# A change to a kernel

A Trainium2 kernel in Tile. Each change is traced through the code before it is run; then its result is given, and at the end why.

## The inputs

From the reference program:

~~~python
D_MODEL = 1024
BATCH = 1
SEQ = 2048
DEPTH = 1
DEC_BATCH = 8
DEC_SEQ = 1
PAST_LEN = 16384
PAGE_SIZE = 128
N_META = 16
POOL_WIDTH = D_MODEL // 2
POOL_WINDOWS = (2, 4, 8, 16)
POOL_GROUPS = len(POOL_WINDOWS)
POOL_GROUP_IN = POOL_WIDTH // POOL_GROUPS
POOL_GROUP_OUT = D_MODEL // POOL_GROUPS
POOL_HIST = max(POOL_WINDOWS) - 1
SSM_WIDTH = D_MODEL // 2
SSM_GROUP_CH = 16
SSM_GROUPS = SSM_WIDTH // SSM_GROUP_CH
SSM_STATE = 64
D_FF = 2816
CONV_W = 3
RMS_EPS = 1e-6
DT_MIN = 1e-3
DT_MAX = 1e-1
IN_COLS = POOL_WIDTH + SSM_WIDTH + 2 * D_MODEL
kernel_name = "hybrid_pool_s5_convffn_decode_step"
_first_inputs = setup_inputs
_narrow_inputs = setup_inputs
~~~

The reference program's inputs, by name, type and shape:

~~~text
x_prompt: float32 [1, 2048, 1024]
x_sample: float32 [8, 1, 1024]
state_pool: float32 [1, 8, 15, 512]
state_ssm_re: float32 [1, 8, 32, 64]
state_ssm_im: float32 [1, 8, 32, 64]
state_conv: float32 [1, 8, 2, 2816]
meta_tokens: float32 [16, 1024]
norm1_g: float32 [1, 1024]
w_in: float32 [1, 1024, 3072]
pool_w: float32 [1, 4, 128, 256]
pool_scale: float32 [1, 1024]
ssm_A_re: float32 [1, 32, 64]
ssm_A_im: float32 [1, 32, 64]
ssm_log_dt: float32 [1, 32]
ssm_B_re: float32 [1, 32, 64, 16]
ssm_B_im: float32 [1, 32, 64, 16]
ssm_C_re: float32 [1, 32, 16, 64]
ssm_C_im: float32 [1, 32, 16, 64]
ssm_D: float32 [1, 512]
w_glu: float32 [1, 512, 2048]
w_out: float32 [1, 1024, 1024]
norm2_g: float32 [1, 1024]
w_up: float32 [1, 1024, 5632]
conv_w: float32 [1, 3, 2816]
conv_b: float32 [1, 2816]
w_down: float32 [1, 2816, 1024]
norm_f_g: float32 [1024]
~~~

## The kernel

This version passes the check below. Parts that the changes do not touch are left out, as marked.

~~~python
import math
from contextlib import ExitStack
import concourse.bass as bass
import concourse.tile as tile
from concourse import mybir
from concourse.masks import make_identity
from concourse._compat import with_exitstack
F32 = mybir.dt.float32
F32R = mybir.dt.float32r
BF16 = mybir.dt.bfloat16
I32 = mybir.dt.int32
AF = mybir.ActivationFunctionType
ALU = mybir.AluOpType
MUL, ADD, SUB, MAX = ALU.mult, ALU.add, ALU.subtract, ALU.max
PSUM = bass.MemoryType.PSUM
DRAM = bass.MemoryType.DRAM
P = 128
D = 1024
KT = 8
DFF = 2816
NF = 22
NMETA = 16
NS = 8
EPS = 1e-6
G = 32
TC = 8
NCH = 258
UC = 16 + NCH
YC = 8 + NCH
MAGIC = 12582912.0
PIECES = [(0, 280), (280, 664), (664, 1048), (1048, 1432), (1432, 1816), (1816, 2072)]
PARTS = [(0, 1), (2, 3, 4, 5)]
SKIP = 14
NG = 2072 - SKIP
GP_PIECES = [(0, 266), (266, 650), (650, 1034), (1034, 1418), (1418, 1802), (1802, 2058)]
NH = 344
NSB = 3
NU = 2 * NH * NSB
NT = 1024
WIN = (2, 4, 8, 16)
def _bits(x, n):
    m, e = math.frexp(x)
    return math.ldexp(round(math.ldexp(m, n)), e - n)
# ... lines 44 to 50 left out
def hybrid_kernel(ctx, tc, x_prompt, x_sample, state_pool, state_re, state_im, state_conv, meta,
                  norm1_g, w_in, pool_w, pool_scale, A_re, A_im, log_dt, B_re, B_im, C_re, C_im,
                  ssm_D, w_glu, w_out, norm2_g, w_up, conv_w, conv_b, w_down, norm_f_g,
                  y_p, y_s, pool_p, re_p, im_p, conv_p, pool_s, re_s, im_s, conv_s,
                  dbg=None, stop=None):
    nc = tc.nc
    V, S, T, GP = nc.vector, nc.scalar, nc.tensor, nc.gpsimd
    dma, gdma = nc.sync.dma_start, nc.gpsimd.dma_start
    dbg = dbg or {}
    x_prompt, state_pool, state_conv = x_prompt[0], state_pool[0], state_conv[0]
    x_sample = x_sample.rearrange("b o d -> (b o) d")
    w_in, w_glu, w_out, w_up, w_down = w_in[0], w_glu[0], w_out[0], w_up[0], w_down[0]
    pool_w = pool_w[0]
    def pool(name, bufs=1, space=None, side=None):
        kw = dict(name=name, bufs=bufs)
        if space is not None:
            kw["space"] = space
        if side is not None:
            kw["side"] = side
        if space is not DRAM:
            kw["reuse_waits"] = "tile"
        return tc.tile_pool(**kw)
# ... lines 73 to 77 left out
    def bank(tag, name):
        return psum.tile([P, 512], F32, tag=tag, name=name, bufs=4)
    U1 = dram.tile([512, TC, UC], F32, name="U1")
    Y1 = dram.tile([512, TC, YC], F32, name="Y1")
    UP = dram.tile([512, 16 + 2064], F32, name="UP")
    PD = dram.tile([D, NG], F32, name="PD")
    GS = dram.tile([D, NG], F32, name="GS")
    TZ = dram.tile([G, P, P], F32, name="TZ")
    MG = [dram.tile([D, b - a], F32, name=f"MG{j}") for j, (a, b) in enumerate(GP_PIECES)]
    X2D = dram.tile([NG, D], F32, name="X2D")
    H2 = dram.tile([D, NU], F32, name="H2")
    SD = [dram.tile([DFF // 2, n, NT], F32, name=f"SD{i}") for i, n in enumerate((2, 2, 3))]
    ident = const.tile([P, P], F32, name="ident")
    make_identity(nc, ident)
    stT = const.tile([P, NS, 2, NF], F32, name="stT")
    colv = const.tile([P, 112], F32, name="colv")
    c_scale, c_cb, c_cw = 16, 24, 46
    warm = const.tile([P, 1], F32, name="warm")
    S.activation(warm, ident[:, 0:1], AF.Square)
    def col(i):
        return colv[:, i:i + 1]
    def split(raw, hi, lo, eng=None):
        S.copy(hi, raw)
        return (eng or V).tensor_tensor(lo, raw, hi.bitcast(F32), op=SUB)
    def load_w(srcs, name):
        raw = wpool.tile([P, 1024], F32, tag="raw", name=f"raw_{name}", bufs=2)
        hi = wpool.tile([P, 1024], F32R, tag="whi", name=f"whi_{name}", bufs=3)
        lo = wpool.tile([P, 1024], F32R, tag="wlo", name=f"wlo_{name}", bufs=3)
        n = 0
        for a, k, src in srcs:
            c = src.shape[-1]
            dst = raw[:, 0:k * (1024 // k)].rearrange("p (k c) -> p k c", k=k)[:, :, a:a + c]
            dma(dst, src)
        split(raw, hi, lo)
        return hi, lo
    def mm3(ps, wh, wl, xh, xl, start, stop):
        T.matmul(ps, wh, xh, start=start, stop=False)
        T.matmul(ps, wh, xl, start=False, stop=False)
        T.matmul(ps, wl, xh, start=False, stop=stop)
    def rest_parts(x, src, r):
        S.copy(x[:, :, 0:r], src)
        V.tensor_tensor(x[:, :, 32:32 + r], src, x[:, :, 0:r].bitcast(F32), op=SUB)
    def rest_products(ps, x, wh, wl, start, stop):
        if not stop:
            T.matmul(ps[0:64, :], x, wh, start=start, stop=False)
        T.matmul(ps[0:32, :], x[:, 0:32], wl, start=False, stop=False)
        if stop:
            T.matmul(ps[0:64, :], x, wh, start=False, stop=True)
    def rest_add(pl, x, ps, r, name):
        t = pl.tile([32, 512], F32, tag="rest", name=f"rest_{name}", bufs=1)[0:r]
        S.copy(t, ps[32:32 + r, :])
        V.tensor_tensor(x, ps[0:r, :], x, op=ADD)
        V.tensor_tensor(x, t, x, op=ADD)
    def rsqrt(pl, out, ss, n, name):
        v = pl.tile([P, 8], F32, tag="rs_v", name=f"rv_{name}", bufs=2)[:, :n]
        h = pl.tile([P, 8], F32, tag="rs_h", name=f"rh_{name}", bufs=2)[:, :n]
        t = pl.tile([P, 8], F32, tag="rs_t", name=f"rt_{name}", bufs=2)[:, :n]
        iy = pl.tile([P, 8], I32, tag="rs_i", name=f"ri_{name}", bufs=2)[:, :n]
# ... lines 136 to 144 left out
    def transpose_split(src, m, hi, lo, off, name):
        for q in range(2):
            ps = bank("B", f"ptr_{name}_{q}")
            v = ps.rearrange("p (k c) -> p k c", k=4)
            for k in range(4):
                kt = 4 * q + k
                T.transpose(v[:, k, 0:m], src[0:m, kt * P:(kt + 1) * P], ident[0:m, 0:m])
            dst = hi[:, 4 * q:4 * q + 4, off:off + m]
            S.copy(dst, v[:, :, 0:m])
            V.tensor_tensor(lo[:, 4 * q:4 * q + 4, off:off + m], v[:, :, 0:m], dst.bitcast(F32), op=SUB)
# ... lines 155 to 160 left out
    for j, (a, b) in enumerate(PIECES):
        hp = h0pool if j in PARTS[0] else h1pool
        hT.append((hp.tile([P, KT, b - a], F32R, name=f"hTh{j}"), hp.tile([P, KT, b - a], F32R, name=f"hTl{j}")))
    usp = evac.tile([P, 4, NS], F32, name="usp")
    ssum = evac.tile([P, 4, NS], F32, name="ssum")
    psamp = evac.tile([16, 512], F32, name="psamp")
    xctx = ExitStack()
    xpool = xctx.enter_context(pool("xpool", side="right"))
    g1B = xpool.tile([P, D], F32, name="g1B")
    def norm_piece(j):
# ... lines 171 to 179 left out
        ss = xpool.tile([P, 4], F32, tag="ss", name=f"ss_{j}", bufs=2)
        rs = xpool.tile([P, 4], F32, tag="rs", name=f"rs_{j}", bufs=2)
# ... lines 182 to 184 left out
        for i, (o, m, p0) in enumerate(tiles):
            xt = xpool.tile([P, D], F32, tag="xt", name=f"xt_{j}_{i}", bufs=4)
# ... lines 187 to 192 left out
            junk = xpool.tile([P, D], BF16, tag="junk", name=f"junk_{j}_{i}", bufs=1)
# ... lines 194 to 204 left out
    def proj(ps, w, j, skip=0):
        hi, lo = w
        xh, xl = hT[j]
        n = PIECES[j][1] - PIECES[j][0] - skip
        for kt in range(KT):
            mm3(ps[:, 0:n], hi[:, kt * P:(kt + 1) * P], lo[:, kt * P:(kt + 1) * P],
                xh[:, kt, skip:], xl[:, kt, skip:], kt == 0, kt == KT - 1)
    def w_in_tile(m, name):
        return load_w([(0, KT, w_in[:, m * P:(m + 1) * P].rearrange("(k p) c -> p k c", p=P))], name)
    def u_ssm(m, j, w):
# ... lines 215 to 218 left out
        us = evac.tile([P, TC * 50], F32, tag="ev", name=f"us_{m}_{j}", bufs=3)
# ... lines 220 to 235 left out
    def u_pool(m, j, w):
# ... lines 237 to 240 left out
        up = evac.tile([P, TC * 50], F32, tag="ev", name=f"up_{m}_{j}", bufs=3)
# ... lines 242 to 263 left out
    vrow = xpool.tile([P, P], F32, tag="sr", name="vrow", bufs=2)
    for r0, n, ap in ((0, 8, norm1_g), (8, 8, norm2_g), (16, 8, pool_scale), (24, NF, conv_b), (46, 3 * NF, conv_w)):
        src = ap.rearrange("o (k p) -> (o k) p", p=P) if ap is not conv_w else ap[0].rearrange("w (k p) -> (w k) p", p=P)
        dma(vrow[r0:r0 + n, 0:P], src)
    pt = bank("B", "pt_c")
# ... lines 269 to 282 left out
    for r0 in range(0, 352, P):
        n = min(P, 352 - r0)
        sr = xpool.tile([P, P], F32, tag="sr", name=f"sr_{r0}", bufs=2)
# ... lines 286 to 289 left out
    st = xpool.tile([120, 512], F32, name="st")
# ... lines 291 to 309 left out
    def pool_d(g, j):
# ... lines 311 to 314 left out
        ut = gpool.tile([P, 400], F32, tag="ut", name=f"ut_{g}_{j}_{len(hT)}", bufs=2)
# ... lines 316 to 318 left out
        while step < w:
            nxt = gpool.tile([P, 400], F32, tag=f"s{step % 3}", name=f"s_{g}_{j}_{step}", bufs=1)
# ... lines 321 to 324 left out
        d = gpool.tile([P, 384], F32, tag="d", name=f"d_{g}_{j}", bufs=1)
        dh = gpool.tile([P, 384], F32R, tag="dh", name=f"dh_{g}_{j}", bufs=2)
        dl = gpool.tile([P, 384], F32R, tag="dl", name=f"dl_{g}_{j}", bufs=2)
# ... lines 328 to 336 left out
    def gate_pool(g, part):
        pr = gpool.tile([P, 256], F32, tag="pwr", name=f"pwr_{g}_{part}", bufs=1)
        ph = gpool.tile([P, 256], F32R, tag="pwh", name=f"pwh_{g}_{part}", bufs=2)
        pl = gpool.tile([P, 256], F32R, tag="pwl", name=f"pwl_{g}_{part}", bufs=2)
# ... lines 341 to 343 left out
        for j in PARTS[part]:
# ... lines 345 to 347 left out
            for i in range(2):
# ... lines 349 to 353 left out
                sg = evac.tile([P, TC * 50], F32, tag="ev", name=f"sg_{m}_{j}", bufs=3)
# ... lines 355 to 359 left out
    def gate_ssm(m, part):
        w = w_in_tile(16 + m, f"gs{part}_{m}")
        for j in PARTS[part]:
# ... lines 363 to 367 left out
            sg = evac.tile([P, TC * 50], F32, tag="ev", name=f"gs_{m}_{j}", bufs=3)
# ... lines 369 to 373 left out
    X = sset.tile([P, G, 9], F32, name="X")
    Y = sset.tile([P, G, 9], F32, name="Y")
    X2 = sset.tile([P, G, 8], F32, name="X2")
    Y2 = sset.tile([P, G, 8], F32, name="Y2")
    TCt = sset.tile([P, G, 33], F32, name="TCt")
    TSt = sset.tile([P, G, 33], F32, name="TSt")
    R8 = sset.tile([P, G], F32, name="R8")
    HZ = sset.tile([P, 2 * P], F32, name="HZ")
    AH = sset.tile([P, 2 * P], F32, name="AH")
    DI = sset.tile([16, G, 16], F32, name="DI")
    FC = sset.tile([P, G], F32, name="FC")
    SM = sset.tile([P, NS, G], F32, name="SM")
    def ssm_setup():
        tctx = ExitStack()
        tp = tctx.enter_context(pool("tset", side="right"))
        H = 64
        def t32(name):
            return tp.tile([P, G], F32, name=name)
        arow = tp.tile([G, 256], F32, name="arow")
# ... lines 393 to 403 left out
        ei = tp.tile([P, G], I32, name="ei")
        def exp(out, x):
            V.tensor_scalar(x, x, 88.0, -87.0, op0=ALU.min, op1=MAX)
            V.tensor_scalar(ek, x, 1.0 / math.log(2.0), MAGIC, op0=MUL, op1=ADD)
            V.tensor_scalar(ek, ek, MAGIC, None, op0=SUB)
            V.scalar_tensor_tensor(er, ek, -LN2H, x, op0=MUL, op1=ADD)
            V.scalar_tensor_tensor(er, ek, -LN2L, er, op0=MUL, op1=ADD)
            V.tensor_scalar(ep, er, 1.0 / 5040, None, op0=MUL)
            for f in (720, 120, 24, 6, 2, 1):
                V.scalar_tensor_tensor(ep, ep, 1.0 / f, er, op0=ADD, op1=MUL)
            V.tensor_scalar(ek, ek, 127.0, 8388608.0, op0=ADD, op1=MUL)
            V.tensor_copy(ei, ek)
            V.scalar_tensor_tensor(out, ep, 1.0, ei.bitcast(F32), op0=ADD, op1=MUL)
        dt, th, mg = t32("dt"), t32("th"), t32("mg")
        exp(dt, ld)
        V.tensor_tensor(th, li, dt, op=MUL)
        V.tensor_tensor(er, lr, dt, op=MUL)
        ex = t32("ex")
        V.tensor_copy(ex, er)
        exp(mg, ex)
        R = tp.tile([P, G, 9], F32, name="R")
# ... lines 425 to 430 left out
        thr = tp.tile([P, G], F32R, name="thr")
# ... lines 432 to 435 left out
        def frac(x, tmp):
            V.tensor_scalar(tmp, x, MAGIC, None, op0=ADD)
            V.tensor_scalar(tmp, tmp, MAGIC, None, op0=SUB)
            V.tensor_tensor(x, x, tmp, op=SUB)
# ... lines 440 to 453 left out
        mul = tp.tile([P, 42], F32, name="mul")
# ... lines 455 to 460 left out
        hpi = tp.tile([P, 1], F32, name="hpi")
        GP.memset(hpi, math.pi / 2)
        for g0 in range(0, G, 8):
            gs = slice(g0, g0 + 8)
            ta = tp.tile([P, 8, 42], F32, tag="ta", name=f"ta_{g0}")
            tb = tp.tile([P, 8, 42], F32, tag="tb", name=f"tb_{g0}")
            td = tp.tile([P, 8, 42], F32, tag="td", name=f"td_{g0}")
# ... lines 468 to 503 left out
        cr = tp.tile([P, G, 8], F32, tag="ta", name="cr")
        ci = tp.tile([P, G, 8], F32, tag="tb", name="ci")
        ct = tp.tile([P, G, 8], F32, tag="td", name="ct")
# ... lines 507 to 518 left out
        xt_ = tp.tile([P, G, 9], F32, name="xt_")
# ... lines 520 to 523 left out
        hs = tp.tile([P, 2 * P], F32, name="hs")
        for c in range(2):
            rows = slice(c * P, (c + 1) * P)
            h = tp.tile([P, 256], F32, tag="h", name=f"h_{c}")
# ... lines 528 to 538 left out
        def bg(x):
            return x.rearrange("p (b g) -> p b g", b=NS)
# ... lines 541 to 543 left out
        dB = tp.tile([16, 512], F32, name="dB")
# ... lines 545 to 551 left out
        for _ in gate_ssm(m, 0):
            pass
    for g in range(4):
        for _ in gate_pool(g, 0):
# ... lines 556 to 558 left out
    BA = wk.tile([P, G, 16], F32, name="BA")
    BB = wk.tile([P, G, 16], F32, name="BB")
    CA = wk.tile([P, G, 16], F32, name="CA")
    CB = wk.tile([P, G, 16], F32, name="CB")
# ... lines 563 to 565 left out
    for dst, src in ((CA, C_re), (CB, C_im)):
        for q in range(4):
            cr_ = wk.tile([P, UC], F32, tag="u", name=f"crow_{dst.name}_{q}", bufs=3)[:, 0:P]
# ... lines 569 to 574 left out
    def wt(g, shape, tag, bufs=1):
        return wk.tile(shape, F32, tag=tag, name=f"{tag}_{g}", bufs=bufs)
    def outer(g, dst, ca, xa, cb, xb, n, op):
        t = wk.tile([P, 16, 9], F32, tag="t1", name=f"t1_{g}_{dst.name}", bufs=2)[:, :, 0:n]
        GP.tensor_tensor(dst, ca[:, g, :, None].to_broadcast([P, 16, n]), xa[:, None, :].to_broadcast([P, 16, n]), op=MUL)
        GP.tensor_tensor(t, cb[:, g, :, None].to_broadcast([P, 16, n]), xb[:, None, :].to_broadcast([P, 16, n]), op=MUL)
        GP.tensor_tensor(dst, dst, t, op=op)
    def ssm_matrices(g):
        e = wt(g, [P, 16, 9], "e", 3)
        f = wt(g, [P, 16, 8], "f", 2)
        outer(g, f, BA, X2[:, g, :], BB, Y2[:, g, :], 8, ADD)
        outer(g, e, CA, X[:, g, :], CB, Y[:, g, :], 9, ADD)
        held[g] = dict(e=e, f=f)
# ... lines 588 to 637 left out
        def turned(dst, x):
            V.tensor_tensor(dst[0:64], x[64:P], si[64:P], op=MUL)
            V.tensor_tensor(dst[64:P], x[0:64], si[0:64], op=MUL)
# ... lines 641 to 652 left out
    def ssm_outputs(g):
        h = held.pop(g)
        py = bank("B", f"pyo_{g}")
        T.matmul(py[:, 0:YC], h["tp"].rearrange("k p t -> k (p t)"), h["u"][:, 8:UC], start=True, stop=False)
        T.matmul(py[:, 0:YC], h["kc"].rearrange("k p t -> k (p t)"), h["gc"][:, 0:YC], start=False, stop=True)
        yo = wt(g, [P, YC], "yo", 2)
        S.copy(yo, py[:, 0:YC])
        nc.scalar.dma_start(Y1[16 * g:16 * g + 16].rearrange("p t c -> (p t) c"), yo)
    STAGES = (ssm_outputs, ssm_states, ssm_tables, ssm_turn, ssm_matrices)
    def ssm_step(i):
        for k, stage in enumerate(STAGES):
            g = i + k - (len(STAGES) - 1)
            if 0 <= g < G:
                stage(g)
    def gate_units():
        for g in range(4):
            yield from gate_pool(g, 1)
        for m in range(8):
            yield from gate_ssm(m, 1)
    n_units, n_steps, done = 64, G + len(STAGES) - 1, 0
    SSM_END = 56
# ... lines 674 to 684 left out
    fr = wk.tile([P, P], F32, tag="sst", name="fr", bufs=3)[0:G]
# ... lines 686 to 688 left out
    for c in range(2):
# ... lines 690 to 692 left out
        sm = wk.tile([P, P], F32, tag="sst", name=f"smo_{c}", bufs=3)
# ... lines 694 to 697 left out
    def col_tiles(j):
        a, b = GP_PIECES[j]
        out = [(0, 10, None)] if j == 0 else []
        o = 10 if j == 0 else 0
        while o < b - a:
            out.append((o, P, a + o - 10))
            o += P
        return out
# ... lines 706 to 709 left out
    z = [(zpool.tile([P, 4, b - a], F32R, name=f"zh{j}"), zpool.tile([P, 4, b - a], F32R, name=f"zl{j}"))
         for j, (a, b) in enumerate(GP_PIECES)]
    def z_piece(j):
# ... lines 713 to 717 left out
        for q in range(2):
            yt = zy.tile([P, 2, TC, 48], F32, tag="yt", name=f"yt_{j}_{q}", bufs=2)
# ... lines 720 to 722 left out
            zf = zy.tile([P, 2, 384], F32, tag="zf", name=f"zf_{j}_{q}", bufs=1 + (j > 1))
            if j == 0:
                yx = zy.tile([P, 2, 10], F32, tag="yx", name=f"yx_{q}", bufs=2)
# ... lines 726 to 734 left out
    def glu_w(i):
        return load_w([(0, 4, w_glu[:, i * P:(i + 1) * P].rearrange("(k p) c -> p k c", p=P)),
                       (P, 4, w_glu[:, D + i * P:D + (i + 1) * P].rearrange("(k p) c -> p k c", p=P))], f"glu{i}")
    def glu(i, w, js):
        wh, wl = w
        for j in js:
            a, b = GP_PIECES[j]
            n = b - a
            gt = zs.tile([P, 384], F32, tag="gt", name=f"gt_{i}_{j}", bufs=3)
            pt = zs.tile([P, 384], F32, tag="pt", name=f"pt_{i}_{j}", bufs=3)
# ... lines 745 to 753 left out
            sg = zs.tile([P, 384], F32, tag="sg", name=f"sgl_{i}_{j}", bufs=2)
            m = zs.tile([P, 384], F32, tag="mm", name=f"mm_{i}_{j}", bufs=2)
# ... lines 756 to 761 left out
    for i, _ in enumerate(units):
# ... lines 763 to 770 left out
    wo_ = [[wo.tile([P, KT, 512], F32R, name=f"wo{n}0") for n in "hl"]]
    wo.tile([P, 64], F32, name="wo_gap")
    wo_.append([wo.tile([P, KT, 512], F32R, name=f"wo{n}1") for n in "hl"])
    def w_out_tile(i):
        raw = zs.tile([P, D], F32, tag="raw", name=f"wor_{i}", bufs=2)
        dma(raw, w_out[i * P:(i + 1) * P, :])
        for h in range(2):
            split(raw[:, 512 * h:512 * (h + 1)], wo_[h][0][:, i, :], wo_[h][1][:, i, :])
    gw = [glu_w(0), glu_w(1)]
    for j in range(6):
# ... lines 781 to 791 left out
    fctx = ExitStack()
    upA = fctx.enter_context(pool("upA", side="right"))
    bctx = ExitStack()
    bpool = bctx.enter_context(pool("bpool", side="right"))
# ... lines 796 to 802 left out
    g2B = osc.tile([P, D], F32, name="g2B")
    begun, last_add = [], [None]
    me = osm.tile([P, KT, 64], F32R, name="me")
    V.memset(me.bitcast(F32), 0.0)
    def later(dst, src):
        with tc.issue_after(begun[0]):
            return dma(dst, src)
    def out_products(j):
        a, b = GP_PIECES[j]
        tiles = col_tiles(j)
        ss = osc.tile([P, 4], F32, tag="ss", name=f"oss_{j}", bufs=2)
        rs = osc.tile([P, 4], F32, tag="rs", name=f"ors_{j}", bufs=2)
# ... lines 815 to 817 left out
        for t, (o, r, p0) in enumerate(tiles):
            mt = osm.tile([P, KT, P], F32, tag="mt", name=f"mt_{j}_{t}", bufs=4)
            m = mt[:, :, 0:r]
            if p0 is None:
                begun.append(dma(m, MGv[j][:, :, o:o + r]).ins)
            else:
                later(m, MGv[j][:, :, o:o + r])
            if p0 is None:
                rest_parts(me, m, r)
            else:
                mh = osm.tile([P, KT, P], F32R, tag="mh", name=f"mh_{j}_{t}", bufs=2)
                ml = osm.tile([P, KT, P], F32R, tag="ml", name=f"ml_{j}_{t}", bufs=2)
                split(m, mh, ml)
            xt = osc.tile([P, D], F32, tag="x2", name=f"x2_{j}_{t}", bufs=4)
# ... lines 832 to 835 left out
                later(xt, x_prompt[p0:p0 + P, :])
            x2.append(xt)
            acc = [bank("A", f"po_{j}_{t}_{h}") for h in range(2)]
            if p0 is None:
                for h in range(2):
                    for k in range(KT):
                        rest_products(acc[h], me[:, k, :], wo_[h][0][:, k, :], wo_[h][1][:, k, :], k == 0, k == KT - 1)
                    rest_add(ost, xt[0:r, h * 512:(h + 1) * 512], acc[h], r, f"o{h}")
            else:
                for h in range(2):
                    for k in range(KT):
                        wH, wL = wo_[h][0][:, k, :], wo_[h][1][:, k, :]
                        T.matmul(acc[h], mh[:, k, :], wH, start=k == 0, stop=False)
                        T.matmul(acc[h], mh[:, k, :], wL, start=False, stop=False)
                        T.matmul(acc[h], ml[:, k, :], wH, start=False, stop=k == KT - 1)
                    c = slice(h * 512, (h + 1) * 512)
                    last_add[0] = V.tensor_tensor(xt[:, c], acc[h], xt[:, c], op=ADD)
            dma(X2D[a + o:a + o + r, :], xt[0:r])
            jk = osc.tile([P, D], BF16, tag="junk", name=f"ojk_{j}_{t}", bufs=1)
            S.activation(jk[0:r], xt[0:r], AF.Square, accum_out=ss[0:r, t:t + 1])
        return ss, rs, x2
    def out_norm(j, ss, rs, x2):
        a = GP_PIECES[j][0]
        tiles = col_tiles(j)
        if j == 0:
            later(g2B, norm2_g[0].partition_broadcast(P))
            zpad = ost.tile([P, KT, NU - NG], F32, name="zpad")
            GP.memset(zpad, 0.0)
            gdma(H2v[:, :, 0:NU - NG], zpad)
        rsqrt(osc, rs[:, 0:len(tiles)], ss[:, 0:len(tiles)], len(tiles), f"n2_{j}")
        for t, (o, r, p0) in enumerate(tiles):
            xs = ost.tile([P, D], F32, tag="xs", name=f"xs_{j}_{t}", bufs=1)
            V.scalar_tensor_tensor(xs[0:r], x2[t][0:r], rs[0:r, t:t + 1], g2B[0:r], op0=MUL, op1=MUL)
            ht = ost.tile([P, KT, P], F32, tag="ht", name=f"ht_{j}_{t}", bufs=2)
            for q in range(2):
                ps = bank("B", f"pn2_{j}_{t}_{q}")
                v = ps.rearrange("p (k c) -> p k c", k=4)
                for k in range(4):
                    T.transpose(v[:, k, 0:r], xs[0:r, (4 * q + k) * P:(4 * q + k + 1) * P], ident[0:r, 0:r])
                S.copy(ht[:, 4 * q:4 * q + 4, 0:r], v[:, :, 0:r])
            if p0 is None:
                parts = ((0, NS, NH), (NS, r, 6))
            else:
                m = min(max(336 - p0, 0), r)
                parts = ((0, m, p0 + 8), (m, r, p0 + m + 16))
            for i0, i1, c in parts:
                if i1 > i0:
                    dma(H2v[:, :, c:c + i1 - i0], ht[:, :, i0:i1])
    hist = upA.tile([P, 2, NF], F32, name="hist")
    gsamp = upA.tile([P, NS, NF], F32, name="gsamp")
    asamp = upA.tile([P, NF, NS], F32, name="asamp")
    def b_tiles(s):
        c0 = 2 * NH * s
        def bt(name):
            return bpool.tile([P, 4, NH], F32, tag="B", name=f"{name}_{s}", bufs=5)
        b11, b21, b12, b22, t = bt("b11"), bt("b21"), bt("b12"), bt("b22"), bt("bt")
        for dst, k0, c in ((b11, 0, c0), (b12, 0, c0 + NH), (b22, 4, c0 + NH), (b21, 4, c0)):
            dma(dst, H2v[:, k0:k0 + 4, c:c + NH])
        ops = {}
        made = []
        def sp(key, src):
            i = SLOTS[(7 * s + len(ops)) % 8]
            x = (xe if i == 7 else xc).tile([P, 2, 4, NH], F32R, tag=f"x{i}", name=f"x{key}_{s}", bufs=1)
            split(src, x[:, 0], x[:, 1], GP if s == 0 and key in (2, 5) else V)
            ops[key] = (x[:, 0], x[:, 1])
        GP.tensor_tensor(t, b12, b11, op=SUB)
        GP.tensor_tensor(b12, b22, b12, op=SUB)
        def make(key):
            if key in ops:
                return ops[key]
            if key == 6:
                made.append(V.tensor_tensor(b11, b22, t, op=SUB))
            if key == 4:
                GP.tensor_tensor(b11, b21, b11, op=SUB)
            sp(key, {1: b11, 6: b11, 7: b12, 5: t, 3: b22, 4: b11, 2: b21}[key])
            return ops[key]
        make.made = made
        return make
    def w_ops(s, f):
        r1 = upA.tile([P, KT, P], F32, tag="r", name=f"wr1_{s}_{f}", bufs=4)
        r2 = upA.tile([P, KT, P], F32, tag="r", name=f"wr2_{s}_{f}", bufs=4)
        later(r1, w_up[:, f * P:(f + 1) * P].rearrange("(k p) c -> p k c", p=P))
        later(r2, w_up[:, DFF + f * P:DFF + (f + 1) * P].rearrange("(k p) c -> p k c", p=P))
        ops = {}
        def sp(key, src):
            hi = fw.tile([P, 4, P], F32R, tag="wh", name=f"wh{key}_{s}_{f}", bufs=9)
            lo = fw.tile([P, 4, P], F32R, tag="wl", name=f"wl{key}_{s}_{f}", bufs=9)
            split(src, hi, lo)
            ops[key] = (hi, lo)
        def st(name):
            return upA.tile([P, 4, P], F32, tag=name, name=f"w{name}_{s}_{f}", bufs=2)
        a11, a12, a21, a22 = r1[:, 0:4, :], r1[:, 4:8, :], r2[:, 0:4, :], r2[:, 4:8, :]
        s2, s3, s4 = st("S2"), st("S3"), st("S4")
        GP.tensor_tensor(s3, a11, a21, op=SUB)
        s1 = a21
        GP.tensor_tensor(s1, a21, a22, op=ADD)
        GP.tensor_tensor(s2, s1, a11, op=SUB)
        GP.tensor_tensor(s4, a12, s2, op=SUB)
        srcs = {1: a11, 6: s2, 7: s3, 5: s1, 3: s4, 4: a22, 2: a12}
        def make(key):
            if key not in ops:
                sp(key, srcs[key])
            return ops[key]
        return make
    def ft(tag, name, bufs=1):
        return fs.tile([P, NH], F32, tag=tag, name=name, bufs=bufs)
    def up(s, f, X, W):
        n = 2 * NH
        nm = f"{s}_{f}"
        pr = {}
        for key in ORDER:
            p_ = psum.tile([P, 512], F32, tag="AB"[key % 2], name=f"pu{key}_{nm}", bufs=4)
            for k in range(4):
                mm3(p_[:, 0:NH], W[key][0][:, k, :], W[key][1][:, k, :], X[key][0][:, k, :], X[key][1][:, k, :], k == 0, k == 3)
            pr[key] = p_[:, 0:NH]
        g = fs.tile([P, n + 2], F32, tag="g", name=f"g_{nm}", bufs=2)
        v = fs.tile([P, n], F32, tag="v", name=f"v_{nm}", bufs=2)
        off = 0 if s == 0 else 2
        if s:
            GP.tensor_copy(g[:, 0:2], hist[:, :, f])
        s1, s16, t, s5 = ft("s1", f"s1_{nm}"), ft("s16", f"s16_{nm}"), ft("t", f"t_{nm}"), ft("s5", f"s5_{nm}")
        S.copy(s1, pr[1])
        V.tensor_tensor(g[:, off:off + NH], pr[2], s1, op=ADD)
        V.tensor_tensor(s16, pr[6], s1, op=ADD)
        S.copy(s5, pr[5])
        V.tensor_tensor(s1, pr[5], s16, op=ADD)
        V.tensor_tensor(g[:, off + NH:off + n], pr[3], s1, op=ADD)
        V.tensor_tensor(t, pr[7], s16, op=ADD)
        GP.tensor_tensor(v[:, NH:n], t, s5, op=ADD)
        V.tensor_tensor(v[:, 0:NH], pr[4], t, op=ADD)
        GP.tensor_copy(hist[:, :, f], g[:, off + n - 2:off + n])
        c = fs.tile([P, n], F32, tag="c", name=f"c_{nm}", bufs=2)
        if s == 0:
            S.copy(gsamp[:, :, f], g[:, NH:NH + 8])
            GP.tensor_copy(g[:, NH + 6:NH + 8], g[:, NH - 2:NH])
            def at(i):
                return bass.AP(tensor=g.tensor, offset=g.offset + 6 + i, ap=[list(g.ap[0]), [NH, 2], [1, NH - 8]])
            cv = c.rearrange("p (h c) -> p h c", h=2)[:, :, 8:]
        else:
            def at(i):
                return g[:, i:i + n]
            cv = c
        S.activation(cv, at(0), AF.Identity, scale=col(c_cw + f), bias=col(c_cb + f))
        V.scalar_tensor_tensor(cv, at(1), col(c_cw + NF + f), cv, op0=MUL, op1=ADD)
        V.scalar_tensor_tensor(cv, at(2), col(c_cw + 2 * NF + f), cv, op0=MUL, op1=ADD)
        if s == 0:
            cs = c[:, NH:NH + 8]
            V.tensor_scalar(cs, stT[:, :, 0, f], col(c_cw + f), col(c_cb + f), op0=MUL, op1=ADD)
            V.scalar_tensor_tensor(cs, stT[:, :, 1, f], col(c_cw + NF + f), cs, op0=MUL, op1=ADD)
            V.scalar_tensor_tensor(cs, gsamp[:, :, f], col(c_cw + 2 * NF + f), cs, op0=MUL, op1=ADD)
            V.memset(c[:, 0:8], 0.0)
        S.activation(c, c, AF.Gelu_apprx_tanh)
        GP.tensor_tensor(c, c, v, op=MUL)
        if s == 0:
            GP.tensor_copy(asamp[:, f, :], c[:, NH:NH + 8])
        inner.append(c)
        if f % 2 == 0:
            return
        ce, co = inner
        inner.clear()
        o = 8 if s == 0 else 0
        w = NH - o
        q0 = s * NH - 8 if s else 0
        rows = slice(f // 2 * P, (f // 2 + 1) * P)
        def put(i, x):
            GP.dma_start(SD[i][rows, :, q0:q0 + w], x[:, :, o:])
        ce, co = [x.rearrange("p (h c) -> p h c", h=2) for x in (ce, co)]
        e = fe.tile([P, 3, NH], F32, tag="e", name=f"e_{nm}", bufs=1)
        put(1, co)
        V.tensor_tensor(e[:, 0], ce[:, 1], co[:, 1], op=ADD)
        V.tensor_tensor(e[:, 1], e[:, 0], ce[:, 0], op=SUB)
        V.tensor_tensor(ce[:, 1], ce[:, 0], ce[:, 1], op=SUB)
        V.tensor_tensor(e[:, 2], co[:, 0], e[:, 1], op=SUB)
        put(0, ce)
        put(2, e)
    inner = []
    ORDER = (1, 2, 6, 5, 3, 7, 4)
    SLOTS = (0, 1, 2, 6, 3, 4, 5, 7)
    def sname(pl, tag, name):
        return pl.tile([P, 4, P], F32, tag=tag, name=name, bufs=2).rearrange("p a b -> p (a b)").bitcast(F32R)
    DPROD = {1: ((0, 0), ((0, 0),)), 2: ((1, 0), ((1, 0),)), 6: ((2, 1), ((1, 1), (0, 1), (0, 0))), 5: ((2, 0), ((0, 1), (0, 0))),
             3: ((2, 2), ((1, 1),)), 7: ((0, 1), ((1, 1), (0, 1))), 4: ((1, 1), ((1, 1), (0, 1), (0, 0), (1, 0)))}
    SIGNS = {6: (SUB, ADD), 5: (SUB,), 7: (SUB,), 4: (SUB, ADD, SUB)}
    def t_tile(key, kp, hi, lo, pl=None):
        raws = []
        for n, (kr, h) in enumerate(DPROD[key][1]):
            raw = (pl or dt).tile([P, 4, P] if pl else [P, 512], F32, tag="S3" if pl else "tr", name=f"tr_{key}_{kp}_{n}", bufs=2 if pl else 6)
            if pl:
                raw = raw.rearrange("p a b -> p (a b)")
            f = 2 * kp + kr
            dma(raw, w_down[f * P:(f + 1) * P, h * 512:(h + 1) * 512])
            raws.append(raw)
        for n, op in enumerate(SIGNS.get(key, ())):
            GP.tensor_tensor(raws[0], raws[0], raws[n + 1], op=op)
        split(raws[0], hi, lo)
        return hi, lo
    def s_tile(key, h, k0):
        i, part = DPROD[key][0]
        nm = f"{key}_{h}_{k0}"
        m = min(2, NF // 2 - k0)
        raw = upA.tile([P, KT, P], F32, tag="r", name=f"sr_{nm}", bufs=4).rearrange("p (k a) b -> p k (a b)", k=2)[:, 0:m]
        hi = dpre.tile([P, 2, 512], F32R, tag="hi", name=f"sh_{nm}", bufs=3)[:, 0:m]
        lo = dpre.tile([P, 2, 512], F32R, tag="lo", name=f"sl_{nm}", bufs=3)[:, 0:m]
        ins = dma(raw, SD[i][k0 * P:(k0 + m) * P, part, h * 512:(h + 1) * 512].rearrange("(k p) c -> p k c", p=P)).ins
        for k in range(m):
            split(raw[:, k], hi[:, k], lo[:, k])
        return hi, lo, ins
    for j in range(4):
        out_norm(j, *out_products(j))
    mk, mw = b_tiles(0), w_ops(0, 0)
    out_norm(4, *out_products(4))
    rest = out_products(5)
    octx.close()
    lctx = ExitStack()
    xc = lctx.enter_context(pool("xc"))
    with tc.high_priority(offset=120):
        for key in ORDER[:3]:
            mk(key)
    tc.add_manual_dep(last_add[0].ins, mk.made[0].ins.name,
                      mybir.DependencyInfo(mybir.DependencyClass.NoSync, mybir.DependencyReason.DATA),
                      reason="the next phase's first operands do not wait behind the last sum")
    pctx.close()
    fw = lctx.enter_context(pool("fw"))
    with tc.high_priority(offset=120):
        for key in ORDER[:3]:
            mw(key)
        mk(ORDER[3])
        mw(ORDER[3])
    out_norm(5, *rest)
    nctx.close()
    fs = lctx.enter_context(pool("fs"))
    xe = lctx.enter_context(pool("xe"))
    fe = lctx.enter_context(pool("fe"))
    for s in range(NSB):
        if s:
            mk = b_tiles(s)
        X = {}
        for f in range(NF):
            if s or f:
                mw = w_ops(s, f)
            W = {}
            for key in ORDER:
                if f == 0:
                    X[key] = mk(key)
                W[key] = mw(key)
            if s == NSB - 1 and f == 0:
                bctx.close()
                dpre = fctx.enter_context(pool("dpre", side="right"))
            if s == NSB - 1 and f == NF - 1:
                s_first = s_tile(1, 0, 0)
                t_first = [t_tile(1, 0, sname(upA, "S2", "th_0"), sname(upA, "S4", "tl_0"), upA),
                           t_tile(1, 1, sname(upA, "S2", "th_1"), sname(upA, "S4", "tl_1"), upA)]
            up(s, f, X, W)
    for q in range(2):
        pq = bank("B", f"pgs_{q}")
        T.transpose(pq[0:88, 0:P], gsamp[:, 4 * q:4 * q + 4, :].rearrange("p b f -> p (b f)"), ident)
        so = ft("s1", f"so_{q}")
        V.tensor_copy(so[0:88, 0:P], pq[0:88, 0:P])
        for i in range(4):
            dma(conv_s[0, 4 * q + i, 1, :].rearrange("(f p) -> f p", p=P), so[i * NF:(i + 1) * NF, 0:P])
    pq = bank("B", "pgp")
    T.transpose(pq[0:44, 0:P], hist.rearrange("p k f -> p (k f)"), ident)
    so = ft("s1", "sop")
    V.tensor_copy(so[0:44, 0:P], pq[0:44, 0:P])
    dma(conv_p[0, 0].rearrange("k (f p) -> (k f) p", p=P), so[0:44, 0:P])
    lctx.close()
    dctx = ExitStack()
    ds_ = dctx.enter_context(pool("ds"))
    dt = dctx.enter_context(pool("dt"))
    gfB = ds_.tile([P, D], F32, name="gfB")
    x1 = [ds_.tile([P, D], F32, name=f"x1_{q}") for q in range(8)]
    x2 = [ds_.tile([P, D], F32, name=f"x2_{q}") for q in range(8)]
    L, R = slice(0, 512), slice(512, D)
    ss = [[[ds_.tile([P, 5], F32, name=f"dss_{r}_{h}_{c}") for c in range(2)] for h in range(2)] for r in range(2)]
    for r in range(2):
        for h in range(2):
            for c in range(2):
                V.memset(ss[r][h][c], 1.0)
    def token_parts(r, q):
        out = []
        starts = (0, 336, 680, NT)
        first = ((0, 672, 1360), (336, 1016, 1704))[r]
        for s in range(NSB):
            a, b = max(q * P, starts[s]), min((q + 1) * P, starts[s + 1])
            if a < b:
                out.append((a - q * P, b - q * P, first[s] + a - starts[s]))
        return out
    def residual(dst, r, q, c):
        for a, b, p in token_parts(r, q):
            dma(dst[a:b], X2D[10 + p:10 + p + b - a, c])
    def half_sum(x, s):
        jk = ds_.tile([P, 512], BF16, tag="junk", name="djk", bufs=1)
        r = x.shape[0]
        S.activation(jk[0:r], x, AF.Square, accum_out=s)
    def last_norm(tiles, s0, s1, name, scaled=False):
        n = len(tiles)
        rs = ds_.tile([P, 5], F32, tag="rs", name=f"drs_{name}", bufs=2)
        V.tensor_tensor(s0, s0, s1, op=ADD)
        rsqrt(ds_, rs[:, 0:n], s0, n, f"nf_{name}")
        for j, (x, r, dst) in enumerate(tiles):
            if scaled and j % 2:
                S.activation(x[0:r], x[0:r], AF.Copy, scale=rs[0:r, j:j + 1])
            elif scaled:
                V.tensor_scalar(x[0:r], x[0:r], rs[0:r, j:j + 1], None, op0=MUL)
            else:
                V.scalar_tensor_tensor(x[0:r], x[0:r], rs[0:r, j:j + 1], gfB[0:r], op0=MUL, op1=MUL)
            for a, b, d in dst:
                dma(d, x[a:b])
    def outputs(r, q):
        return [(a, b, y_p[0, p:p + b - a, :]) for a, b, p in token_parts(r, q)]
    xs = ds_.tile([NS, D], F32, name="xsamp")
    se = ds_.tile([P, NF, 64], F32R, name="se")
    def samples_add(ae, cols, name):
        t = ds_.tile([32, 512], F32, tag="rest", name=f"rest_{name}", bufs=1)[0:NS]
        S.copy(t, ae[32:32 + NS, :])
        V.tensor_tensor(t, ae[0:NS, :], t, op=ADD)
        for c in cols:
            V.tensor_tensor(xs[:, c], t, xs[:, c], op=ADD)
    SAMPLES = {1: (0, (L, R)), 2: (1, (L,)), 5: (0, (R,)), 3: (1, (R,))}
    DORDER = (1, 2, 6, 5, 3, 7, 4)
    NP = NF // 2
    tops = {}
    def t_make(key, kp):
        if (key, kp) not in tops:
            tops[key, kp] = t_tile(key, kp, *[dt.tile([P, 512], F32R, tag=f"t{n}", name=f"t{n}_{key}_{kp}", bufs=13) for n in "hl"])
    def finish(key, h, j, acc):
        q = 4 * h + j
        a, b = x1[q], x2[q]
        if key == 1:
            S.copy(b[:, L], acc)
            V.tensor_tensor(a[:, L], acc, a[:, L], op=ADD)
        elif key == 2:
            V.tensor_tensor(a[:, L], acc, a[:, L], op=ADD)
            half_sum(a[:, L], ss[0][h][0][:, j:j + 1])
        elif key == 6:
            V.tensor_tensor(b[:, L], acc, b[:, L], op=ADD)
            GP.tensor_tensor(a[:, R], a[:, R], b[:, L], op=ADD)
        elif key == 5:
            V.tensor_tensor(a[:, R], acc, a[:, R], op=ADD)
            V.tensor_tensor(b[:, R], acc, b[:, R], op=ADD)
        elif key == 3:
            V.tensor_tensor(a[:, R], acc, a[:, R], op=ADD)
            half_sum(a[:, R], ss[0][h][1][:, j:j + 1])
        elif key == 7:
            V.tensor_tensor(b[:, L], acc, b[:, L], op=ADD)
            GP.tensor_tensor(b[:, R], b[:, R], b[:, L], op=ADD)
            half_sum(b[:, R], ss[1][h][1][:, j:j + 1])
            xr = ds_.tile([P, 512], F32, tag="xr", name=f"xr_{q}", bufs=2)
            residual(xr, 1, q, L)
            GP.tensor_tensor(b[:, L], b[:, L], xr, op=ADD)
            if h == 1:
                GP.tensor_tensor(b[:, R], b[:, R], gfB[:, R], op=MUL)
        else:
            V.tensor_tensor(b[:, L], b[:, L], acc, op=SUB)
            half_sum(b[:, L], ss[1][h][0][:, j:j + 1])
            if h == 1:
                GP.tensor_tensor(b[:, L], b[:, L], gfB[:, L], op=MUL)
    for k in range(2):
        tops[1, k] = t_first[k]
    for n, key in enumerate(DORDER):
        for h in range(2):
            acc = [bank("AB"[h], f"pd_{key}_{h}_{j}") for j in range(4)]
            last = (key, h) == (DORDER[-1], 1)
            ae = bank("B", f"pde_{key}") if h == 0 and key in SAMPLES else None
            ops = []
            for k0 in range(0, NP, 2):
                ks = range(k0, min(k0 + 2, NP))
                if h == 0:
                    for k in ks:
                        t_make(key, k)
                elif n + 1 < len(DORDER) and k0 % 4 == 0:
                    t_make(DORDER[n + 1], k0 // 2)
                    t_make(DORDER[n + 1], k0 // 2 + 1)
                sh, sl, ins = s_first if (key, h, k0) == (1, 0, 0) else s_tile(key, h, k0)
                for k in ks:
                    ops.append((k, sh[:, k - k0], sl[:, k - k0]))
                def products(j, k, xh, xl):
                    c = slice(j * P, (j + 1) * P)
                    th, tl = tops[key, k]
                    T.matmul(acc[j], xh[:, c], th, start=k == 0, stop=False)
                    T.matmul(acc[j], xh[:, c], tl, start=False, stop=False)
                    T.matmul(acc[j], xl[:, c], th, start=False, stop=k == NP - 1)
                if not (last and k0 >= NP - 3):
                    for o in ops:
                        for j in range(4):
                            products(j, *o)
                    if ae is not None:
                        if key != 1:
                            rests = [o[0] for o in ops]
                        else:
                            rests = (range(0, 4), range(4, 8), range(8, NP))[k0 // 2 - 3] if k0 > 4 else ()
                        for k in rests:
                            rest_products(ae, se[:, 2 * k + SAMPLES[key][0], :], *tops[key, k], k == 0, k == NP - 1)
                    ops = []
                if (key, h) == (1, 0):
                    if k0 == 0:
                        V.memset(se.bitcast(F32), 0.0)
                        rest_parts(se, asamp, NS)
                    with tc.issue_after(ins):
                        if k0 in (4, 6):
                            for q in range(2 * k0 - 8, 2 * k0 - 4):
                                residual(x1[q], 0, q, slice(0, D))
                        if k0 == 6:
                            dma(xs, X2D[0:NS, :])
                        if k0 == 8:
                            dma(gfB, norm_f_g.partition_broadcast(P))
                if (key, h) == (2, 0) and k0 in (4, 6, 8, 10):
                    with tc.issue_after(ins):
                        for q in range(k0 - 4, k0 - 2):
                            residual(x2[q][:, R], 1, q, R)
            for j in range(4):
                for o in ops:
                    products(j, *o)
                finish(key, h, j, acc[j])
            if ae is not None:
                samples_add(ae, SAMPLES[key][1], f"{key}")
            if key == 3:
                tiles = [(x1[4 * h + j], P, outputs(0, 4 * h + j)) for j in range(4)]
                if h == 0:
                    for c, cols in enumerate((L, R)):
                        half_sum(xs[:, cols], ss[0][0][c][0:NS, 4:5])
                    tiles.append((xs, NS, [(0, NS, y_s.rearrange("b o d -> (b o) d"))]))
                m = len(tiles)
                last_norm(tiles, ss[0][h][0][:, 0:m], ss[0][h][1][:, 0:m], f"0_{h}")
            if key == 4:
                tiles = [(x2[4 * h + j], P, outputs(1, 4 * h + j)) for j in range(4)]
                for j in range(0, 4, 4 - 2 * h):
                    e = slice(j, j + 4 - 2 * h)
                    last_norm(tiles[e], ss[1][h][0][:, e], ss[1][h][1][:, e], f"1_{h}_{j}", scaled=h == 1)
    dctx.close()
    fctx.close()
_INS = ['x_prompt', 'x_sample', 'state_pool', 'state_ssm_re', 'state_ssm_im', 'state_conv', 'meta_tokens',
        'norm1_g', 'w_in', 'pool_w', 'pool_scale', 'ssm_A_re', 'ssm_A_im', 'ssm_log_dt', 'ssm_B_re', 'ssm_B_im',
        'ssm_C_re', 'ssm_C_im', 'ssm_D', 'w_glu', 'w_out', 'norm2_g', 'w_up', 'conv_w', 'conv_b', 'w_down', 'norm_f_g']
_OUTS = [(1, 2048, 1024), (8, 1, 1024), (1, 1, 15, 512), (1, 1, 32, 64), (1, 1, 32, 64), (1, 1, 2, 2816),
         (1, 8, 15, 512), (1, 8, 32, 64), (1, 8, 32, 64), (1, 8, 2, 2816)]
def kernel(**inputs):
    import numpy as _np
    import concourse.bacc as _bacc
    import concourse.tile as _tile
    from concourse import mybir as _mybir
    from concourse.bass_utils import run_bass_kernel_spmd as _run
    nc = _bacc.Bacc("TRN2", target_bir_lowering=False, num_devices=1)
    arrays, args = {}, []
    for name in _INS:
        a = _np.ascontiguousarray(inputs[name])
        arrays[f"in_{name}_dram"] = a
        args.append(nc.dram_tensor(f"in_{name}_dram", a.shape, _mybir.dt.from_np(a.dtype), kind="ExternalInput").ap())
    for i, shape in enumerate(_OUTS):
        args.append(nc.dram_tensor(f"out_{i}_dram", shape, F32, kind="ExternalOutput").ap())
    with _tile.TileContext(nc, schedule_with_timeline_sim=True) as tc:
        hybrid_kernel(tc, *args)
    r = _run(nc, [arrays], core_ids=[0])
    return tuple(r.results[0][f"out_{i}_dram"] for i in range(len(_OUTS)))
~~~

## The check

Each version is built for the chip and then run in the instruction-level simulator with its race detector on. The run must end, and the outputs must be finite and agree with the reference within bounds. A version can fail by a data race, a semaphore race, a deadlock, NaN or inf, wrong values, a read of memory that it has not written, or a refusal by the build. The simulator fills memory that was never written with NaN and refuses most reads of bytes that still belong to an earlier tile. Tile gives a tile its slot at its first write; tiles of one tag take their slots in the order in which the code first writes them, while other ready work may be reordered; a deadlock over slots is found when the kernel is built. The race detector takes semaphore waits and drains, with what follows from them, as order. Queue order serves between TensorE's matmuls and transposes, except in the row-tile case below; on another engine it does not order a compute instruction's write after an earlier compute instruction's read, whatever the distance. It also counts as data races, when nothing orders them, two engines on one PSUM bank and 32-partition quadrant, reads included; two matmuls from different row tiles of one tiling mode into one bank and quadrant; and two Pool instructions in which different Q7 cores both read or both write the same 16 partitions, the cores being counted from each operand's start partition. A wait on an engine's compute instruction covers its earlier compute instructions. Most reads of SBUF or PSUM bytes last written under another tensor's name are refused, padding included.

## Change 1, to the kernel above

~~~diff
--- before.py
+++ after.py
@@ -1015,6 +1015,7 @@
         return pl.tile([P, 4, P], F32, tag=tag, name=name, bufs=2).rearrange("p a b -> p (a b)").bitcast(F32R)
     DPROD = {1: ((0, 0), ((0, 0),)), 2: ((1, 0), ((1, 0),)), 6: ((2, 1), ((1, 1), (0, 1), (0, 0))), 5: ((2, 0), ((0, 1), (0, 0))),
              3: ((2, 2), ((1, 1),)), 7: ((0, 1), ((1, 1), (0, 1))), 4: ((1, 1), ((1, 1), (0, 1), (0, 0), (1, 0)))}
+    t_last = [None]
     SIGNS = {6: (SUB, ADD), 5: (SUB,), 7: (SUB,), 4: (SUB, ADD, SUB)}
     def t_tile(key, kp, hi, lo, pl=None):
         raws = []
@@ -1023,7 +1024,7 @@
             if pl:
                 raw = raw.rearrange("p a b -> p (a b)")
             f = 2 * kp + kr
-            dma(raw, w_down[f * P:(f + 1) * P, h * 512:(h + 1) * 512])
+            t_last[0] = dma(raw, w_down[f * P:(f + 1) * P, h * 512:(h + 1) * 512]).ins
             raws.append(raw)
         for n, op in enumerate(SIGNS.get(key, ())):
             GP.tensor_tensor(raws[0], raws[0], raws[n + 1], op=op)
@@ -1100,8 +1101,17 @@
     dma(conv_p[0, 0].rearrange("k (f p) -> (k f) p", p=P), so[0:44, 0:P])
     lctx.close()
     dctx = ExitStack()
+    dt = dctx.enter_context(pool("dt"))
+    tops = {}
+    def t_make(key, kp):
+        if (key, kp) not in tops:
+            tops[key, kp] = t_tile(key, kp, *[dt.tile([P, 512], F32R, tag=f"t{n}", name=f"t{n}_{key}_{kp}", bufs=13) for n in "hl"],
+                                   upA if (key, kp) in ((1, 2), (1, 3)) else None)
+    for k in range(2):
+        tops[1, k] = t_first[k]
+    for k in range(2, 6):
+        t_make(1, k)
     ds_ = dctx.enter_context(pool("ds"))
-    dt = dctx.enter_context(pool("dt"))
     gfB = ds_.tile([P, D], F32, name="gfB")
     x1 = [ds_.tile([P, D], F32, name=f"x1_{q}") for q in range(8)]
     x2 = [ds_.tile([P, D], F32, name=f"x2_{q}") for q in range(8)]
@@ -1154,10 +1164,6 @@
     SAMPLES = {1: (0, (L, R)), 2: (1, (L,)), 5: (0, (R,)), 3: (1, (R,))}
     DORDER = (1, 2, 6, 5, 3, 7, 4)
     NP = NF // 2
-    tops = {}
-    def t_make(key, kp):
-        if (key, kp) not in tops:
-            tops[key, kp] = t_tile(key, kp, *[dt.tile([P, 512], F32R, tag=f"t{n}", name=f"t{n}_{key}_{kp}", bufs=13) for n in "hl"])
     def finish(key, h, j, acc):
         q = 4 * h + j
         a, b = x1[q], x2[q]
@@ -1190,8 +1196,6 @@
             half_sum(b[:, L], ss[1][h][0][:, j:j + 1])
             if h == 1:
                 GP.tensor_tensor(b[:, L], b[:, L], gfB[:, L], op=MUL)
-    for k in range(2):
-        tops[1, k] = t_first[k]
     for n, key in enumerate(DORDER):
         for h in range(2):
             acc = [bank("AB"[h], f"pd_{key}_{h}_{j}") for j in range(4)]
@@ -1231,13 +1235,13 @@
                     if k0 == 0:
                         V.memset(se.bitcast(F32), 0.0)
                         rest_parts(se, asamp, NS)
-                    with tc.issue_after(ins):
-                        if k0 in (4, 6):
-                            for q in range(2 * k0 - 8, 2 * k0 - 4):
+                if key == 1 and k0 in ((8, 10), (0, 2, 4))[h]:
+                    with tc.issue_after(t_last[0] if h == 0 else ins):
+                        if k0 in (8, 10, 2, 4):
+                            for q in range({8: 0, 10: 2, 2: 4, 4: 6}[k0], {8: 2, 10: 4, 2: 6, 4: 8}[k0]):
                                 residual(x1[q], 0, q, slice(0, D))
-                        if k0 == 6:
+                        else:
                             dma(xs, X2D[0:NS, :])
-                        if k0 == 8:
                             dma(gfB, norm_f_g.partition_broadcast(P))
                 if (key, h) == (2, 0) and k0 in (4, 6, 8, 10):
                     with tc.issue_after(ins):
~~~

### Trace

1. The diff, hunk by hunk.
- Hunk 1 adds `t_last = [None]`, a Python cell.
- Hunk 2 stores in `t_last[0]` the `.ins` of each `w_down` load in `t_tile`.
- Hunk 3 opens pool `dt` before `ds`. It moves `tops` and `t_make` up, gives (1,2) and (1,3) their raw tile from `upA` tag `S3`, and makes `t_make(1, k)` for k = 2..5 before the `ds_` tiles exist.
- Hunks 4 and 5 delete the old `tops`, `t_make` and the `t_first` assignments.
- Hunk 6 moves the loads of `x1`, `xs` and `gfB`. They were at (1,0) with k0 4, 6, 8. They are now at key 1, h = 0 with k0 8, 10, and h = 1 with k0 0, 2, 4.

2. Hunks 1 and 2. Is `t_last[0]` set before its first use? The first use is key 1, h = 0, k0 = 8. By then `t_make(1, 8)` and `t_make(1, 9)` have run, so the cell holds the (1,9) load. At k0 = 10, `ks = range(10, 11)`, and the cell holds the (1,10) load. Those loads are on `nc.sync`, as are the residual loads, so the order edge joins instructions of one queue and points backwards in code order. Nothing circular comes from it: the (1,9) raw needs only a `tr` slot freed by an earlier split. Closed by `t_last[0] = dma(...).ins`.

3. Hunk 3, the closure on `dt`. `t_tile` reads `(pl or dt)` when called. The two `t_first` calls pass `upA`, so `dt` is not evaluated there. The first call that does need it is `t_make(1, 2)`, for its hi and lo tiles, after `dt = dctx.enter_context(pool("dt"))`. The assignment `dt, th, mg` is local to `ssm_setup`. Names such as `t0_1_2` and `tr_1_2_0` are each made once.

4. Hunk 3, tag `S3`. Its two slots last held the raws of (1,0) and (1,1), whose only readers are the two instructions of `split`. `t_tile(1, 2, ...)` then writes slot one and `t_tile(1, 3, ...)` slot two. Shape `[P, 4, P]` is 2 KiB a partition, as the tag already has. The hi and lo copies of (1,0) and (1,1) live in `S2` and `S4`, which the new calls do not touch. `upA` belongs to `fctx`, closed at the very end, so it is open.

5. Hunk 3, tags `t0`, `t1` and space. Does prefetching more (1,k) tiles run past 13 buffers? Key 1 needs k = 2..10, nine tiles per tag. At h = 1 the next key is prefetched at k0 = 0, 4, 8: `t_make(2, 0)`, `(2, 1)`, `(2, 2)`, `(2, 3)`, `(2, 4)`, `(2, 5)`, six more, so 15 in all. The 14th and 15th wait for the oldest key 1 tiles, k = 2 and k = 3. Their last uses are the h = 1 products at k0 = 2, and the tiles that wait are (2,4) and (2,5), made at k0 = 8. Those products come earlier in the TensorE stream, so no cycle follows. The moved calls keep the order of the tag, k = 2, 3, 4, .... The total space is the same sum of `ds` and `dt`, only in swapped order.

6. Hunks 4 and 5. `tops[1, 0]` and `tops[1, 1]` are now set earlier, before any `t_make`. In the loop, `t_make(1, 0)` to `t_make(1, 5)` find the key and return. No reader precedes the definition.

7. Hunk 6, `x1`. `((8, 10), (0, 2, 4))[h]` gives, for h = 0: k0 = 8 loads q = 0, 1, and k0 = 10 loads q = 2, 3. For h = 1: k0 = 2 loads q = 4, 5, and k0 = 4 loads q = 6, 7. `finish(1, 0, j)` reads `x1[0..3]` after the k0 loop ends at 10, and `finish(1, 1, j)` reads `x1[4..7]` after the h = 1 loop. Each tile is written before `V.tensor_tensor(a[:, L], acc, a[:, L], op=ADD)`.

8. Hunk 6, `gfB`. It is loaded at key 1, h = 1, k0 = 0. The first readers are `last_norm` at key 3 and `finish` at key 7, both later. Closed by the order of `DORDER`.

9. Hunk 6, `xs`. k0 = 0 is not in `(8, 10, 2, 4)`, so the `else` runs `dma(xs, X2D[0:NS, :])`, and 0 is in the tuple only for h = 1. At h = 0, k0 is 8 or 10, and both take the residual branch. So `xs` has no load during h = 0. Does anything read `xs` before h = 1? `ae = bank("B", ...) if h == 0 and key in SAMPLES else None` opens `ae` for key 1 at h = 0, since `SAMPLES[1] = (0, (L, R))`. Inside the `h` loop, after the `finish` calls, stands `if ae is not None: samples_add(ae, SAMPLES[key][1], f"{key}")`. It runs `V.tensor_tensor(xs[:, c], t, xs[:, c], op=ADD)` for L and for R.

10. Who wrote those bytes by then? `xs = ds_.tile([NS, D], F32, name="xsamp")` has no memset, and the only load of it is the moved one. The `xs` of `out_norm` is another, local tile. So the first instruction on `xsamp` is an add that takes the whole `[8, 512]` half as an input with nothing written under that name. Its bytes are either never written or left by a tile of a closed pool. Could Tile put the later DMA first? Dependencies follow code order: the DMA is traced after the add and overwrites what the add reads and writes, so it is held behind it.

11. Consequence beyond the read: the DMA then replaces both halves with the plain residual, losing the key 1 product for the samples. That would give wrong values in `y_s`, but the bad read comes earlier.

12. Remaining place: the `se` memset and `rest_parts` stay under `(key, h) == (1, 0)` with k0 = 0, before the first `rest_products` at k0 = 6. `ins` at h = 1 comes from `s_tile(1, 1, k0)`, which is defined.

13. Weighing. The prefetch, the slots and the `x1` and `gfB` moves all close. The `xs` load has slipped past its first reader, on every schedule. The first thing met should be the add reading `xsamp` before any write; NaN or wrong sample rows would follow only if that read were let through. A refusal at build is less likely, because the add also writes the tile and so gives it a slot. The forecast is a read of unwritten or foreign bytes.

Verdict before the run: it reads memory that it has not written, or goes out of bounds (chance of passing: 2 in 100).

### Result

The version read memory that it had not written, or went out of bounds.

~~~text
RuntimeError: Attempt to read data for sbuf tensor xsamp_22303 (id: 3484) accessed memory that's potentially conflicting with
  - x2_2_18731 (line 898, id: 2853)
  - c_2_21_22200 (line 967, id: 3442)
~~~

## Trying a fix

Steps 9 and 10 found this fault: `xsamp_22303` is the tile `xs`. Its unwritten bytes still belong to `x2_2_18731` (line 898, key 2, s 2) and `c_2_21_22200` (line 967), tiles of the closed `lctx` pools. The load must precede `samples_add` at key 1, h 0.

~~~diff
--- before.py
+++ after.py
@@ -1241,6 +1241,7 @@
                             for q in range({8: 0, 10: 2, 2: 4, 4: 6}[k0], {8: 2, 10: 4, 2: 6, 4: 8}[k0]):
                                 residual(x1[q], 0, q, slice(0, D))
-                        else:
+                        if k0 == 10:
                             dma(xs, X2D[0:NS, :])
+                        if k0 == 0:
                             dma(gfB, norm_f_g.partition_broadcast(P))
                 if (key, h) == (2, 0) and k0 in (4, 6, 8, 10):
~~~

The tuple admits k0 = 10 only at h = 0, so `xs` is loaded once, before `samples_add`, and its rows keep the key 1 product. `gfB` stays at h = 1, k0 = 0. No tile or space is added. The load waits for the old owners of its bytes, which finish without it. The remaining risk is a later race or slot fault that the refused read hid; a pass is likely. Chance of passing: 90 in 100.

The patched version passed the check.

The run confirms the cause: with `xs` loaded ahead of `samples_add`, the check passes, though the patched version was not run on a chip. The patch cures the fault and keeps the prefetch and the moves of `x1` and `gfB`. It gives up only the later place of the `xs` load, which the change had put at h = 1. The old place, k0 = 6 at h = 0, also precedes the reader. No run tested the other hunks alone.

## Why change 1 failed

The deciding rule is the check's own: most reads of bytes that still belong to an earlier tile are refused, this add's among them. Before the change `xs` was loaded at (1, 0), k0 = 6, ahead of `samples_add`, and that order protected the add. By the code a chip would be harmed too: the late load overwrites the sum, so `y_s` loses the key 1 product (not run).

The trace in hindsight. Steps 9 and 10 decided it and hold. Two details elsewhere are wrong. In step 3 the names are like `th_1_2`, since `n` runs over `"hl"`; likewise the tags in step 5 are `th` and `tl`. In step 2 the (1,9) raw is the sixth `tr` tile, after (1,4) to (1,8), and the tag has 6 buffers, so it needs no slot freed by an earlier split. The result settles step 10's open choice: the bytes were left by earlier tiles. The lost product of step 11 stays not run; in the patched version the load comes before the add.

To carry over. When a load moves under a new loop condition, list which trips reach each branch and set the first of them against the tile's first reader, accumulating adds included. An `else` on a merged guard can push a load into a later pass than its first reader.
